# A change to a kernel

A Trainium2 kernel in raw Bass. Each change is traced through the code before it is run; then its result is given, and at the end why.

## The inputs

From the reference program:

~~~python
D_MODEL = 1024
BATCH = 1
SEQ = 256
DEPTH = 2
GRID_W = 64
CTX_LEN = 256
EPS = 1e-6
N_BRANCH = 4
BRANCH_W = 512
POOL_GROUPS = 4
POOL_GC = BRANCH_W // POOL_GROUPS
POOL_WINDOWS = (2, 4, 8, 16)
DIFF_HEADS = 4
DIFF_DH = 64
DIFF_DV = BRANCH_W // DIFF_HEADS
DIFF_QBLOCK = 128
ROPE_BASE = 10000.0
SGU_GROUPS = 4
SGU_GC = BRANCH_W // SGU_GROUPS
SGU_CHUNK = 128
NA_HEADS = 8
NA_DH = BRANCH_W // NA_HEADS
NA_WIN_R = 8
NA_WIN_C = 16
N_EXPERTS = 16
EC_CAPACITY = 2
D_EXPERT = 1024
COL_SIZES = (
    DIFF_HEADS * 2 * DIFF_DH,
    BRANCH_W,
    BRANCH_W,
    BRANCH_W,
    DIFF_HEADS * 2 * DIFF_DH,
    BRANCH_W,
    BRANCH_W,
    BRANCH_W,
    BRANCH_W,
    N_BRANCH * D_MODEL,
)
KV_COLS = sum(COL_SIZES[:4])
IN_COLS = sum(COL_SIZES)
kernel_name = "hybrid_gated_branch_dit_block"
_drawn_inputs = setup_inputs
def setup_inputs(seed: int = 0) -> dict:
    key = jax.random.key(seed)
    ks = jax.random.split(key, 24)
    nrm = lambda k, shape, s: jax.random.normal(k, shape, jnp.float32) * s
    D, L, E, F = D_MODEL, DEPTH, N_EXPERTS, D_EXPERT
    return {
        'x': nrm(ks[0], (BATCH, SEQ, D), 1.0),
        'c': nrm(ks[1], (BATCH, D), 1.0),
        'ctx': nrm(ks[2], (BATCH, CTX_LEN, D), 1.0),
        'c_ctx': nrm(ks[3], (D,), 1.0),
        'w_mod': nrm(ks[4], (L, D, 6 * D), 0.5 * D ** -0.5),
        'b_mod': nrm(ks[5], (L, 6 * D), 0.02),
        'norm1_g': 1.0 + nrm(ks[6], (L, D), 0.02),
        'norm2_g': 1.0 + nrm(ks[7], (L, D), 0.02),
        'w_in': nrm(ks[8], (L, D, IN_COLS), D ** -0.5),
        'pool_w': nrm(ks[9], (L, POOL_GROUPS, POOL_GC, POOL_GC), POOL_GC ** -0.5),
        'pool_scale': 1.0 + nrm(ks[10], (L, BRANCH_W), 0.1),
        'diff_lambda': nrm(ks[11], (L, 4, DIFF_DH), 0.1),
        'diff_subln_g': 1.0 + nrm(ks[12], (L, DIFF_DV), 0.02),
        'sgu_norm_g': 1.0 + nrm(ks[13], (L, BRANCH_W), 0.02),
        'sgu_w': nrm(ks[14], (L, SGU_GROUPS, SGU_CHUNK, SGU_CHUNK), SGU_CHUNK ** -0.5),
        'sgu_b': 1.0 + nrm(ks[15], (L, SGU_GROUPS, SGU_CHUNK), 0.1),
        'na_rpb': nrm(ks[16], (L, NA_HEADS, 2 * NA_WIN_R - 1, 2 * NA_WIN_C - 1), 0.1),
        'w_br': nrm(ks[17], (L, N_BRANCH, BRANCH_W, D), BRANCH_W ** -0.5),
        'w_out': nrm(ks[18], (L, D, D), D ** -0.5),
        'router_w': nrm(ks[19], (L, D, E), D ** -0.5),
        'moe_w1': nrm(ks[20], (L, E, D, F), D ** -0.5),
        'moe_w3': nrm(ks[21], (L, E, D, F), D ** -0.5),
        'moe_w2': nrm(ks[22], (L, E, F, D), F ** -0.5),
        'final_g': 1.0 + nrm(ks[23], (D,), 0.02),
    }
def setup_inputs(seed=0):
    import zlib
    import numpy as np
    out = dict(_drawn_inputs(seed))
    spreads = {}
    factors = {'norm1_g': 5.33,
     'norm2_g': 5.848,
     'diff_lambda': 3.451,
     'diff_subln_g': 8.0,
     'sgu_norm_g': 8.0,
     'sgu_b': 3.22,
     'na_rpb': 8.0,
     'final_g': 2.908}
    for name, (base, spread) in spreads.items():
        noise = np.random.default_rng([zlib.crc32(name.encode()), seed]).standard_normal(out[name].shape)
        drawn = base * np.exp(spread * noise) if base else spread * noise
        out[name] = __import__('jax').numpy.asarray(drawn.astype(out[name].dtype))
    for name, factor in factors.items():
        out[name] = (out[name] * factor).astype(out[name].dtype)
    return out
~~~

## The kernel

This version passes the check below. Parts that the changes do not touch are left out, as marked.

~~~python
import math
from contextlib import ExitStack
import numpy as np
import concourse.bass as bass
from concourse import mybir
D = 1024
T = 256
L = 2
GRID_W = 64
NBR = 4
E = 16
CAP = 2 * T // E
# ... lines 13 to 16 left out
KD = D // 128
MQ = 256
PQ = D // MQ
NEG = -1.0e30
NSLOT = 6
# ... lines 22 to 32 left out
OPEN, OPEN_BANKS, OPEN_MODS = 4, (0, 4, 1, 5), (6, 3)
POOL_AFTER = (("dq", 2), ("dq", 3), ("nq", 0), ("nq", 1))
NW = 4 * len(GROUPS)
NC_ALL = NW + NBR * KD + KD
MERGE_ORDER = (0, 2, 1, 3)
KV_CHUNKS = 4 * (1 + max(i for i, g in enumerate(GROUPS) if g[0] in KV))
C_ID, C_SELC, C_SELH = 0, 128, 136
# ... lines 40 to 43 left out
C_IOTA, C_MASK = 1036, 1068
C_CNT = 1132
C_ALL = C_CNT + 4 * 16
P_POOLW, P_SGUW, P_RW, P_SGUB, P_LAM = 0, 512, 1024, 1152, 1664
P_PSC, P_SUBG, P_SGUG = 1920, 1924, 1925
P_ALL = 1929
# ... lines 50 to 83 left out
        self.sem, self.per_layer = sem, per_layer
    def at(self, layer, count):
        return self.sem, sum(self.per_layer[:layer]) + count
# ... lines 87 to 95 left out
def w_units(l):
    units, later, nw, na, nt = [], [], 0, 0, 0
    for i, (name, kind, col) in enumerate(GROUPS):
        wide = name in KV or streams(l) == 2
        tiles = 4 if wide else 2
        for ch in range(4):
            q = 4 * i + ch
            if kind == "f":
                units.append(dict(kind="w", name=name, ch=ch, q=q, tokens=2 * T if wide else T,
                                  bank=OPEN_BANKS[q] if l == 0 and q < OPEN else nw % 4,
# ... lines 106 to 200 left out
def paired(v, k):
    return v.rearrange("t (j p r) -> t j r p", p=128, r=4)[:, k // 4, k % 4, :]
def build(nc, A, out):
# ... lines 204 to 209 left out
    with ctx:
        def sb(name, shape, dt=f32, where=ctx):
            return where.enter_context(nc.sbuf_tensor(name, shape, dt))
        def signal(name, *per_layer):
            return Signal(ctx.enter_context(nc.semaphore(name)), list(per_layer))
# ... lines 215 to 218 left out
        par = ring_par[:, NSLOT * 1024:NSLOT * 1024 + P_ALL]
# ... lines 220 to 235 left out
        modA = sb("modA", [128, 2, 2, KD])
        modB = sb("modB", [128, 2, 2, KD])
# ... lines 238 to 241 left out
        lgT, shT = selp[:, 0:128], selp[:, 128:256]
# ... lines 243 to 253 left out
        PS = ctx.enter_context(nc.psum_tensor("PS", [128, 8, 512], f32))
# ... lines 255 to 289 left out
        xT = xn
        def at_tile(m):
            return (m + 2) % 4
# ... lines 293 to 296 left out
        xsT = unit_of(6)[:, 0:1024].rearrange("p (a b) -> p a b", a=KD)
        hid = unit_of(6)[:, 1024:2048]
        sil = unit_of(7)[:, 1024:2048]
        toks = sil
# ... lines 301 to 303 left out
        def weighted(l, a, s):
# ... lines 305 to 309 left out
            first = 2 * s if a == 3 else 4
# ... lines 311 to 317 left out
        ident = cst[:, C_ID:C_ID + 128]
        cosT, sinT = cst[:, C_COS:C_COS + T], cst[:, C_SIN:C_SIN + T]
        iota1 = cst[:, C_IOTA:C_IOTA + CAP]
        ss, ms, rstd = small[:, 0:4], small[:, 4:8], small[:, 8:12]
# ... lines 322 to 333 left out
        at = work[:, 4:6, :]
# ... lines 335 to 337 left out
        NT = [2 * streams(l) for l in range(L)]
# ... lines 339 to 432 left out
        NM = NBR * KD
# ... lines 434 to 443 left out
        m_hi = signal("m_hi", KD, KD)
        m_lo = signal("m_lo", KD, KD)
        x_back = counter("x_back")
        mix_sum = signal("mix_sum", *[2 * n for n in NT])
        mix_gated = signal("mix_gated", *[2 * n for n in NT])
        POOL_ADDS = [(0, 1, 2, 5) if n == 4 else (0,) for n in NT]
# ... lines 450 to 456 stand in the diff
        shift_logits = signal("shift_logits", 1, 1)
        shift_spread = signal("shift_spread", 1, 1)
        shift_turned = signal("shift_turned", 1, 1)
        shift_copied = signal("shift_copied", 1, 1)
        logitsT = signal("logitsT", 1, 1)
        logitsT_copied = signal("logitsT_copied", 1, 1)
# ... lines 463 to 473 left out
        GE = [128 // (CAP * streams(l)) for l in range(L)]
        NP = [E // g for g in GE]
        def packs(name, n0, n1):
            return signal(name, n0 * NP[0], n1 * NP[1])
        sel_ready = packs("sel_ready", 2, 1)
        selg_ready = packs("selg_ready", 2, 1)
        gathered = packs("gathered", 2, 2)
# ... lines 481 to 488 stand in the diff
        h3_sum = packs("h3_sum", 1, 1)
        sil_ready = packs("sil_ready", 2, 2)
        hid_ready = packs("hid_ready", 2, 2)
        hidT_made = packs("hidT_made", 2, 2)
        hidT_act = packs("hidT_act", 1, 1)
        hidT_dve = packs("hidT_dve", 1, 1)
        y_sum = packs("y_sum", 1, 1)
        y_ready = packs("y_ready", 2, 2)
        comb_sum = packs("comb_sum", 2 * NT[0], 2 * NT[1])
        comb_x = packs("comb_x", 2 * NT[0], 2 * NT[1])
# ... lines 499 to 576 left out
        def mod_pairs(l):
            order = tr_banks(l)
            if l == 0:
                return [(s, kp, order.index((s, kp))) for kp in range(4) for s in range(2)]
            if l:
                return [(s, kp, n) for n, (s, kp) in enumerate(order)]
        def mod_bank(l, n):
# ... lines 584 to 589 stand in the diff
            if c in POOL_ADDS[l]:
                return mix_x_pool.at(l, POOL_ADDS[l].index(c) + 1)
            return mix_x_dve.at(l, DVE_ADDS[l].index(c) + 1)
        def comb_bank(l, j, h):
            return (6, 4)[h] if streams(l) == 2 else 6 + h - 2 * j
        def last_bank(j, h, s):
            return 2 * j + h if s == 0 else (6, 7, 4, 5)[2 * j + h]
# ... lines 597 to 605 left out
        def _(sync):
# ... lines 607 to 610 left out
            def load_items(lo, hi):
                for n in range(lo, hi):
# ... lines 613 to 616 left out
                    if kind == "open_mod":
# ... lines 618 to 620 left out
                        src = w_mod_v[0, :, 2 * kp:2 * kp + 2, c:c + 512]
                    elif kind == "open_w":
                        half, pair = idx // 2, idx % 2
                        dst = dst.rearrange("p (q n) -> p q n", q=2)
                        src = A["w_in"][0, 2 * pair:2 * pair + 2, :, half * 512:(half + 1) * 512].rearrange("q p n -> p q n")
                    elif kind == "mod":
                        ml, part = mod_of(l, idx // KD)
                        src = w_mod_v[ml, :, idx % KD, part * D:(part + 1) * D]
                    elif kind == "br":
                        src = A["w_br"][l, idx]
                        dst = dst[:, 0:512]
                    elif idx < NW + NM:
                        src = A["w_in"][l, idx]
                    else:
                        src = w_out_v[l, idx - NW - NM]
                    sync.dma_start(dst, src).then_inc(loaded[n % NSLOT], 16)
# ... lines 637 to 651 left out
            def spread_gates(l, n):
                ml, part = mod_of(l, n)
                NS = streams(ml)
# ... lines 655 to 659 left out
                for s in range(NS):
                    if part == 2:
                        sync.dma_start(g1b[:, s, :], row(s, 128)).then_inc(gate_loaded.sem, 16)
                    else:
                        n_ = 128 // NS
                        sync.dma_start(g2r[s * n_:(s + 1) * n_, :], row(s, n_)).then_inc(gate_loaded.sem, 16)
# ... lines 666 to 677 left out
            sync.dma_start(par[:, :], A["par"][0]).then_inc(par_loaded[0], 16)
            sync.dma_start(cst[:, C_FIRST:], A["cst"][:, C_FIRST:]).then_inc(consts_loaded, 16)
            sync.dma_start(bm[:, :, :], A["gate_bias"][0]).then_inc(gate_bias_loaded[0], 16)
            for l in range(L):
                end = max(n for n, it in enumerate(items) if it[1] == l) + 1
                late = end - NSLOT * len(late_mod(l))
                G = GE[l]
# ... lines 685 to 687 left out
                def load_slot(i, n, first, pieces=1, c=0):
# ... lines 689 to 700 left out
                    else:
                        sync.wait_ge(e_freed[s], i * G + (freed_before(l, s) + PIECES - 1 + turn))
# ... lines 703 to 711 left out
                def load_extra(n, pieces=1, c=0):
# ... lines 713 to 718 left out
                    elif e == 1:
                        sync.wait_ge(*shift_logits.at(l, 1))
# ... lines 721 to 725 left out
                def load_last():
                    for n0 in range(0, 6 * G, 2):
# ... lines 728 to 733 left out
                        for c, piece in enumerate(pieces):
                            for n in (n0, n0 + 1):
                                _, s, turn = e_place(l, n, False)
                                if c == 0:
                                    sync.wait_ge(e_freed[s], (NP[l] - 1) * G + (freed_before(l, s) + PIECES - 1 + turn))
# ... lines 739 to 786 left out
        def _(pe):
# ... lines 788 to 822 left out
            def mod_products(l, n, stationary, w, first, last):
                o = PS[:, mod_bank(l, n), 0:MQ]
                by_fours = w.rearrange("q (a p b c) -> q a b p c", a=2, b=2, c=2)
                for j in range(PQ):
                    if mod_of(l, n)[1] in (3, 4):
                        dst = o[32 * j:32 * j + 32, :].rearrange("q (p c) -> q p c", c=2)
                        src = by_fours[:, j // 2, j % 2, :, :]
                    else:
                        dst, src = o[32 * j:32 * j + 32, :], w[:, j * MQ:(j + 1) * MQ]
# ... lines 832 to 866 left out
            def open_mod(i):
# ... lines 868 to 871 left out
                for kk in range(2):
                    for jj in range(2):
                        j = 2 * kk + jj
                        o = PS[32 * j:32 * j + 32, OPEN_MODS[n], 0:MQ]
                        ins = nc.tensor.matmul(o, cond[:, 2 * kp + kk, :], w[:, kk, jj * MQ:(jj + 1) * MQ], start=(kp == 0),
# ... lines 877 to 934 left out
            for l in range(L):
                NS = streams(l)
# ... lines 937 to 945 left out
                for u in units:
# ... lines 947 to 971 left out
                    bank = PS[:, u["bank"], :]
# ... lines 973 to 1140 left out
                    output(KD - 1, m)
                def turn_rows(m):
                    pe.wait_ge(*chunk_added(l, 2 * m))
                    pe.wait_ge(*chunk_added(l, 2 * m + 1))
                    for k in range(KD):
                        i = nc.tensor.transpose(PS[:, 2 * m + k // 4, k % 4 * 128:(k % 4 + 1) * 128],
                                                paired(x[:, m, :], k), ident)
# ... lines 1148 to 1155 stand in the diff
                    return i
# ... lines 1157 to 1179 stand in the diff
                    .then_inc(shift_turned.sem, 1)
                pe.wait_ge(*logitsT_copied.at(l, 1))
                nc.tensor.transpose(PS[:, LB, 0:rows], lgT[0:rows, :], cst[0:rows, C_ID:C_ID + rows])\
                    .then_inc(logits.sem, 1)
                late = [(MS[l] - 1, k) for k in range(KD)] if late_mod(l) else []
                for n, k in late[:2]:
                    mod_chunk(l, n, k)
                keep_busy(1)
                pe.wait_ge(*aff_ready.at(l, 1))
                for j in range(2):
                    i = nc.tensor.transpose(PS[0:NS * E, 1, j * 128:(j + 1) * 128],
                                            aff[:, j, 0:NS, :].rearrange("p a b -> p (a b)"), ident)
# ... lines 1192 to 1196 left out
                for j in range(2):
                    i = nc.tensor.transpose(PS[:, 2, j * 32:j * 32 + NS * E], afR[0:NS * E, 0, j * 128:(j + 1) * 128],
                                            cst[0:NS * E, C_ID:C_ID + NS * E])
                i.then_inc(maskT_made.sem, 1)
                pe.wait_ge(*maskT_ready.at(l, 1))
                mm(PS[:, 3, 0:NS * E], cst[:, C_TRI:C_TRI + 128], msk[:, 0, 0:NS * E], True, True)
                mm(PS[:, 3, 32:32 + NS * E], cst[:, C_ONE:C_ONE + 128], msk[:, 0, 0:NS * E], True, False)
                mm(PS[:, 3, 32:32 + NS * E], cst[:, C_TRI:C_TRI + 128], msk[:, 1, 0:NS * E], False, True)\
                    .then_inc(count_made.sem, 1)
                keep_busy(2)
                G = GE[l]
                W = G * CAP
# ... lines 1209 to 1231 stand in the diff
                        ins = nc.tensor.transpose(PS[:, 6, j * 128:(j + 1) * 128], selg[:, j, :], ident)
                    ins.then_inc(combT_made.sem, 1)
                def turn_hidden(i):
                    when(hid_ready, 2, 2, i)
                    for bk in range(2):
                        for k4 in range(4):
                            k = 4 * bk + k4
                            ins = nc.tensor.transpose(PS[:, bk, k4 * 128:(k4 + 1) * 128],
                                                      paired(hid, k), ident)
                        ins.then_inc(hidT_made.sem, 1)
                def expert(i, first, last, w, between=None):
                    bank, done_ = ((0, h1_sum), (2, h3_sum), (4, y_sum))[w]
                    src = xsT if w < 2 else hidT
                    n = 2 * G * w
                    for j in range(2):
                        if j == 1 and between is not None:
                            between()
                        for two in range(0, G, 2):
                            pieces = last_pieces(l).get(n + two) if last else None
                            for g in (two, two + 1):
                                extra, s, turn_ = e_place(l, n + g, first)
                                if extra is not None:
                                    pe.wait_ge(extra_loaded[extra], 16 * (l + 1, l + 1, PIECES * (l + 1), PIECES)[extra])
                                elif pieces is None:
                                    pe.wait_ge(e_loaded[s], i * (16 * G) + 16 * (loaded_before(l, s) + in_pieces(l, s, turn_ if first else 1)
                                                                                  + turn_ + 1))
                            for kk in range(4):
                                k = 4 * j + kk
                                if pieces is not None and kk % (4 // len(pieces)) == 0:
                                    pe.wait_ge(pieces[kk * len(pieces) // 4], 32 * (l + 1))
                                for h in range(2):
                                    for g in (two, two + 1):
                                        extra, s, _ = e_place(l, n + g, first)
                                        space = espace[s] if extra is None else xspace[extra]
                                        for st in range(NS):
                                            r = st * W + g * CAP
                                            ins = nc.tensor.matmul(
                                                PS[r:r + CAP, bank + h, :], src[:, k, r:r + CAP],
                                                space[:, kk * D + h * 512:kk * D + (h + 1) * 512],
                                                start=(k == 0), stop=(k == KD - 1), tile_position=(0, r))
                                        piece = first and extra is None and n + g < ESLOT
                                        if h == 1 and (kk == 3 and not (j == 1 and g == G - 1) or kk < 3 and piece):
                                            ins.then_inc(e_freed[s] if extra is None else extra_used, 1)
                        n += G
                    ins.then_inc(done_.sem, 1)
                    when(done_, 1, 1, i)
                    extra, s, _ = e_place(l, n - 1, first)
                    pe.sem_inc(e_freed[s] if extra is None else extra_used, 1)
                def combine(i, j):
                    when(combT_ready, 1, 1, i)
                    for h in range(2):
                        if j == 0:
                            when(y_ready, 2, h + 1, i)
                        elif NS == 2:
                            when(comb_x, 2 * NT[l], 2 * (h + 1), i)
                        for st in range(NS):
# ... lines 1288 to 1296 stand in the diff
                    if not first:
                        when(comb_x, 2 * NT[l], 2 * NT[l], i - 1)
                    if not last:
                        gather(i + 1)
                    turn_hidden(i)
                    if not last:
                        turn_tokens(i + 1)
                    turn_weights(i)
                    when(hidT_act, 1, 1, i)
# ... lines 1306 to 1313 stand in the diff
                pack(NP[l] - 1, False, True)
                if l == 0:
                    when(combT_ready, 1, 1, NP[l] - 1)
                    for j in range(2):
                        for h in range(2):
                            when(y_ready, 2, h + 1, NP[l] - 1)
                            for st in range(2):
                                rows = slice(st * W, (st + 1) * W)
                                mm(PS[:, last_bank(j, h, st), :], combT[rows, j, :], ysb[rows, h * 512:(h + 1) * 512],
# ... lines 1323 to 1328 left out
        def _(act):
# ... lines 1330 to 1333 left out
            def open_high(i):
# ... lines 1335 to 1338 left out
                nc.scalar.activation(wr[:, :, 0, i % 2 * 512:i % 2 * 512 + 512],
                                     ring[:, slot, :].rearrange("p (q n) -> p q n", q=2), ACT.Copy).then_inc(w_hi.sem, 1)
            def high(l, j):
# ... lines 1342 to 1347 left out
                nc.scalar.activation(wr[:, j % 2, 0, :], ring[:, slot, :], ACT.Copy).then_inc(w_hi.sem, 1)
# ... lines 1349 to 1371 left out
            def part_modulated(l, t):
# ... lines 1373 to 1376 left out
                    for kk in range(2):
                        k = 2 * kp + kk
                        ins = nc.scalar.activation(htmp[:, t % 4, kk * T:(kk + 1) * T],
# ... lines 1380 to 1382 left out
                    ins.then_inc(tmp_act.sem, 1)
# ... lines 1384 to 1414 left out
            for l in range(L):
                NS = streams(l)
# ... lines 1417 to 1427 left out
                for u in units:
# ... lines 1429 to 1435 left out
                    bank = PS[:, u["bank"], :]
                    if u["kind"] == "pool":
                        g = u["g"]
                        act.wait_ge(*aux_sum.at(l, n_aux))
                        nc.scalar.activation(region["pz"][:, g, 0:tok], bank[:, 0:tok], ACT.Copy,
                                             scale=par[:, P_PSC + g:P_PSC + g + 1]).then_inc(w_act.sem, 1)
                        continue
                    if u["kind"] == "tile":
                        act.wait_ge(*(chunk_sum.at(l, u["q"] + 1) if u["last"] else tile_sum.at(l, u["sums"])))
# ... lines 1445 to 1449 left out
                    if u["name"] in ("su", "sv"):
                        nc.scalar.activation(o, bank[:, 0:w], ACT.Gelu_apprx_tanh).then_inc(w_act.sem, 1)
# ... lines 1452 to 1454 left out
                    elif u["name"] == "dq":
                        nc.scalar.activation(o, bank[:, 0:w], ACT.Copy, scale=0.125).then_inc(w_act.sem, 1)
                    else:
                        nc.scalar.activation(o, bank[:, 0:w], ACT.Copy).then_inc(w_act.sem, 1)
                blocks, nb = BL[l], NB[l]
                tr, tr_n = TU[l]
                def attention(i_):
                    for u in tr:
                        if u["slot"] == i_ and u["kind"] == "o":
# ... lines 1464 to 1466 left out
                            nc.scalar.activation(region["dq"][:, :, s * T + qt * 128:s * T + (qt + 1) * 128],
                                                 PS[:, 2 + u["t"] % 2, :].rearrange("p (a b) -> p a b", a=4),
                                                 ACT.Copy, scale=subg).then_inc(at_act.sem, 1)
# ... lines 1470 to 1481 left out
                    if i_ < nb:
# ... lines 1483 to 1488 left out
                        for a in range(2):
                            ins = nc.scalar.activation(p_t[:, i_ % 2, a, 0:nk], PS[:, a, 0:nk], ACT.Exp,
                                                       bias=nmx[:, i_ % 2, a:a + 1],
                                                       accum_out=rs[:, i_ % 2, a:a + 1])
                        ins.then_inc(exps.sem, 1)
                    for u in tr:
                        if u["slot"] == i_ and u["by"] == "act" and u["kind"] == "p":
# ... lines 1496 to 1501 left out
                            nc.scalar.activation(at[:, u["t"] % 2, 0:nkt * 128], PS[:, 2 + u["t"] % 2, 0:nkt * 128],
                                                 ACT.Copy).then_inc(at_act.sem, 1)
# ... lines 1504 to 1516 left out
                def projection_high(n):
# ... lines 1518 to 1524 left out
                    nc.scalar.activation(wbr(n)[:, 0, :], ring[:, slot, 0:512], ACT.Copy).then_inc(wbr_hi.sem, 1)
# ... lines 1526 to 1549 left out
                for k in range(KD):
                    act.wait_ge(*merged.at(l, NM - KD + k + 1))
                    act.wait_ge(*chunk_sum.at(l, NW + NM))
                    nc.scalar.activation(tokens_of(l, 0, k, 0, tok), mT[l][:, k, :], ACT.Copy, scale=0.5).then_inc(m_hi.sem, 1)
# ... lines 1554 to 1561 left out
                def turned_copy(m):
                    act.wait_ge(*turned_x.at(l, 2 * m + 1))
                    nc.scalar.activation(xT[:, at_tile(m), 0:512], PS[:, 2 * m, :], ACT.Copy).then_inc(turned_act.sem, 1)
                def added_square(m):
                    act.wait_ge(*chunk_added(l, 2 * m))
                    square(2 * l + 1, m, chunk_added(l, 2 * m + 1))
                if NT[l] == 4:
# ... lines 1569 to 1586 stand in the diff
                                     ACT.Copy).then_inc(shift_copied.sem, 1)
                act.wait_ge(*r_max.at(l, 1))
                nc.scalar.activation(rex[:, 0:NT[l], :], lgt[:, 0:NT[l], :], ACT.Exp).then_inc(r_exp.sem, 1)
                act.wait_ge(*logits.at(l, 1))
                act.wait_ge(*rstd_done.at(2 * l + 1, NS))
                for m in range(NT[l]):
                    nc.scalar.activation(xn[:, at_tile(m), :], x[:, m, :], ACT.Copy, scale=rstd[:, m:m + 1])\
                        .then_inc(xn_ready.sem, 1)
                def when(sig, n, k, i):
                    sem, val = sig.at(l, k)
                    act.wait_ge(sem, i * n + val)
                def token_copy(i):
                    when(gathered, 2, 1, i)
                    nc.scalar.activation(toks[:, 0:512], PS[:, 6, :], ACT.Copy).then_inc(tok_act.sem, 1)
                def pack(i, last):
# ... lines 1602 to 1612 left out
                    nc.scalar.activation(combT[:, :, :].rearrange("p a b -> p (a b)"), PS[:, 6, 0:256],
                                         ACT.Copy).then_inc(combT_ready.sem, 1)
# ... lines 1615 to 1619 left out
            for m in range(2):
# ... lines 1621 to 1623 left out
                nc.scalar.activation(o_, o_, ACT.Copy, scale=rstd[:, m:m + 1]).then_inc(fin_act, 1)
        @block.gpsimd
        def _(pool):
            steps = [0]
            def step(ins):
                steps[0] += 1
                ins.then_inc(pool_step, 1)
# ... lines 1631 to 1636 left out
            def roots(nn, *which):
                for s in which:
                    pool.wait_ge(*mean_done.at(nn, s + 1))
                    c = norm_pair(nn, s)
                    pool.tensor_tensor(rstd[:, c], ms[:, c], half[:, 0:2], ALU.pow).then_inc(rstd_done.sem, 1)
            def norm_roots(nn, n_streams):
                for s in range(n_streams):
                    pool.wait_ge(*sq_done.at(nn, 2 * s + 2))
                    c = norm_pair(nn, s)
                    inverse_root(ss[:, c], ms[:, c], rstd[:, c], 2, 1.0 / D, rstd_done.sem)
            pool.memset(cond[:, :, :], 0.0).then_inc(cond_ready, 1)
            pool.memset(half, -0.5).then_inc(half_ready, 1)
            pool.memset(rwm[:, :, KD * E:], 0.0).then_inc(half_ready, 1)
# ... lines 1650 to 1653 left out
            for l in range(L):
                NS = streams(l)
                tok = NS * T
                if l:
                    pool.wait_ge(extra_used, sum(EXTRA[:l]))
                    pool.dma_start(par[:, :], A["par"][l]).then_inc(par_loaded[l], 16)
# ... lines 1660 to 1705 left out
                for h in range(8):
                    th = tb[:, 6 * h:6 * h + 6, :]
                    ins = pool.tensor_tensor(th, th, cst[:, C_MASK:C_MASK + GRID_W].unsqueeze(1).broadcast_to([128, 6, GRID_W]),
                                             ALU.add)
                ins.then_inc(bias_masked.sem, 1)
# ... lines 1711 to 1713 left out
                for c in POOL_ADDS[l]:
# ... lines 1715 to 1717 left out
                    pool.tensor_tensor(xs_, xs_, mix_tmp(c), ALU.add).then_inc(mix_x_pool.sem, 1)
                norm_roots(2 * l + 1, NS)
            for m in range(2):
                pool.wait_ge(*mean_done.at(4, m + 1))
                pool.tensor_tensor(rstd[:, m:m + 1], ms[:, m:m + 1], half[:, 0:1], ALU.pow).then_inc(rstd_done.sem, 1)
        @block.vector
        def _(dve):
            steps = [0]
            def step(ins):
                steps[0] += 1
                ins.then_inc(dve_step, 1)
# ... lines 1729 to 1798 left out
            def mean_square(nn, s):
                dve.wait_ge(*sq_done.at(nn, 2 * s + 2))
                c = norm_pair(nn, s)
                nc.vector.tensor_scalar(ms[:, c], ss[:, c], 1.0 / D, EPS, ALU.mult, ALU.add).then_inc(mean_done.sem, 1)
# ... lines 1803 to 1815 left out
            def part_modulated(l, t):
# ... lines 1817 to 1820 left out
                    for kk in range(2):
                        k = 2 * kp + kk
                        ins = nc.vector.tensor_scalar(htmp[:, t % 4, kk * T:(kk + 1) * T],
# ... lines 1824 to 1826 left out
                    ins.then_inc(tmp_dve.sem, 1)
# ... lines 1828 to 1835 left out
            def add_last(l, places):
                for s, j, h in places:
                    dve.wait_ge(*comb_sum.at(l, 2 * NT[l] * (NP[l] - 1) + 4 * j + 2 * h + s + 1))
                    xs_ = x[:, 2 * s + j, h * 512:(h + 1) * 512]
                    nc.vector.tensor_tensor(xs_, xs_, PS[:, last_bank(j, h, s), :], ALU.add).then_inc(comb_x.sem, 1)
# ... lines 1841 to 1857 left out
            for half in range(2):
                ks = slice(4 * half, 4 * half + 4)
# ... lines 1860 to 1883 left out
            for l in range(L):
                NS = streams(l)
# ... lines 1886 to 1912 left out
                for u in units:
# ... lines 1914 to 1921 left out
                    if u.get("by") == "dve":
                        bank = PS[:, u["bank"], :]
                        if u["kind"] == "rope":
# ... lines 1925 to 1930 left out
                            nc.vector.tensor_tensor(two, two, turned, ALU.add).then_inc(w_dve.sem, 1)
                            dve.wait_ge(*w_dve.at(l, u["nth"]))
                        elif u["kind"] == "f":
# ... lines 1934 to 1942 left out
                            nc.vector.tensor_tensor(u_, u_, t_, ALU.mult).then_inc(w_dve.sem, 1)
                            dve.wait_ge(*w_dve.at(l, u["nth"]))
                        else:
                            if u["kind"] == "tile":
                                dve.wait_ge(*(chunk_sum.at(l, u["q"] + 1) if u["last"] else tile_sum.at(l, u["sums"])))
# ... lines 1948 to 1955 left out
                            elif u["name"] == "dq":
                                nc.vector.tensor_scalar(o, bank[:, 0:w], 0.125, None, ALU.mult).then_inc(w_dve.sem, 1)
                            else:
                                nc.vector.tensor_copy(o, bank[:, 0:w]).then_inc(w_dve.sem, 1)
                    if u["kind"] == "w" and u["name"] == "pz" and u["ch"] == 1:
# ... lines 1961 to 1963 left out
                        for m in range(2 * NS):
                            step(nc.vector.bn_stats(vst[:, m, :], v_[:, m, :]))
                            ins = nc.vector.bn_aggr(vmv[:, m, :], vst[:, m, :])
                        ins.then_inc(v_stats.sem, 1)
                    if u["kind"] == "w" and u["name"] == "pz" and u["ch"] == 3:
                        dve.wait_ge(*v_rstd.at(l, 1))
                        for m in range(2 * NS):
                            nc.vector.tensor_scalar(v_[:, m, :], v_[:, m, :], vmv[:, m, 0:1], vrstd[:, m:m + 1],
                                                    ALU.subtract, ALU.mult).then_inc(v_norm.sem, 1)
                blocks, nb = BL[l], NB[l]
                tr, tr_n = TU[l]
                def probabilities(i_):
# ... lines 1976 to 1983 left out
                    if 0 <= b < nb:
# ... lines 1985 to 1987 left out
                        if kind == "diff":
# ... lines 1989 to 1993 left out
                            nc.vector.scalar_tensor_tensor(out=p_t[:, b % 2, 0, 0:nk], in0=p_t[:, b % 2, 1, 0:nk],
                                                           scalar=r_[:, 1:2], in1=p_t[:, b % 2, 0, 0:nk],
                                                           op0=ALU.mult, op1=ALU.add).then_inc(probs.sem, 1)
                        else:
                            r_ = rr[:, b % 2, 0:2]
                            step(nc.vector.reciprocal(r_, rs[:, b % 2, :]))
                            for a in range(2):
                                ins = nc.vector.tensor_scalar(p_t[:, b % 2, a, 0:nk], p_t[:, b % 2, a, 0:nk], r_[:, a:a + 1],
                                                              None, ALU.mult)
                            ins.then_inc(probs.sem, 1)
                def attention(i_):
# ... lines 2005 to 2026 left out
                    if (i_ - 5) % 4 == 0 and 0 <= g < NG[l] and blocks[4 * g][0] == "diff":
# ... lines 2028 to 2032 left out
                        nc.vector.tensor_scalar(oms, oss, 1.0 / 128, EPS, ALU.mult, ALU.add).then_inc(o_mean.sem, 1)
# ... lines 2034 to 2051 left out
                for u in MERGE[l]:
# ... lines 2053 to 2058 left out
                    for e, ((what, arg), after) in enumerate(zip(events, events[1:] + [(None, None)])):
# ... lines 2060 to 2065 left out
                        elif what == "proj":
# ... lines 2067 to 2071 left out
                            first = u["p"] == 0
# ... lines 2073 to 2099 left out
                for s in range(NS):
                    ins = nc.vector.tensor_tensor(rwm[:, s, 0:KD * E].rearrange("p (k e) -> p k e", k=KD), rw, modA[:, 1, s, :].unsqueeze(2).broadcast_to([128, KD, E]),
                                                  ALU.mult)
                ins.then_inc(rw_scaled.sem, 1)
# ... lines 2104 to 2106 left out
                def turned_copy(m, h):
                    dve.wait_ge(*turned_x.at(l, 2 * m + h + 1))
                    nc.vector.tensor_copy(xT[:, at_tile(m), h * 512:(h + 1) * 512], PS[:, 2 * m + h, :])\
                        .then_inc(turned_dve.sem, 1)
                def residual(c):
# ... lines 2112 to 2114 left out
                    nc.vector.tensor_tensor(xs_, xs_, mix_tmp(c), ALU.add).then_inc(mix_x_dve.sem, 1)
                for c in range(2 * NT[l]):
# ... lines 2117 to 2119 left out
                    nc.vector.tensor_tensor(mix_tmp(c), PS[:, c, :], g1b[:, c // 4, (c % 2) * 512:(c % 2 + 1) * 512],
                                            ALU.mult).then_inc(mix_gated.sem, 1)
# ... lines 2122 to 2128 left out
                rows = 32 * NT[l]
                dve.wait_ge(*logitsT.at(l, 1))
                nc.vector.tensor_copy(lgT[0:rows, :], PS[0:rows, logits_bank(l), 0:128]).then_inc(logitsT_copied.sem, 1)
# ... lines 2132 to 2138 left out
                nc.vector.tensor_tensor(lg, lg, rconst[:, 0:NT[l], 0:E], ALU.add).then_inc(logits_ready.sem, 1)
# ... lines 2140 to 2146 left out
                nc.vector.tensor_tensor(aff[:, :, 0:NS, :].rearrange("p j s e -> p s j e"),
                                        rex[:, 0:NT[l], :].rearrange("p (s j) e -> p s j e", j=2),
                                        rinv[:, 0:NT[l]].rearrange("p (s j) -> p s j", j=2).unsqueeze(3)
                                        .broadcast_to([128, NS, 2, E]), ALU.mult).then_inc(aff_ready.sem, 1)
                RE = NS * E
                dve.wait_ge(*affT_made.at(l, 1))
                src = PS[0:RE, 1, 0:T]
                for r in range(CAP // 8):
                    step(nc.vector.max(top[0:RE, 8 * r:8 * r + 8], src))
                    step(nc.vector.match_replace(afR[0:RE, (r + 1) % 2, :], top[0:RE, 8 * r:8 * r + 8], src, -1.0))
                    src = afR[0:RE, (r + 1) % 2, :]
# ... lines 2158 to 2165 left out
                nc.vector.tensor_tensor(place[:, :, 0:NS, :].rearrange("p j s e -> p j (s e)"),
                                        PS[:, 3, 0:64].rearrange("p (j e) -> p j e", j=2)[:, :, 0:RE],
                                        msk[:, :, 0:RE], ALU.mult).then_inc(place_ready.sem, 1)
                dve.wait_ge(*place_ready.at(l, 1))
                def when(sig, n, k, i):
                    sem, val = sig.at(l, k)
                    dve.wait_ge(sem, i * n + val)
                def picks(s):
                    return selp[:, s * 2 * G * CAP:(s + 1) * 2 * G * CAP].rearrange("p (j g c) -> p j g c", j=2, g=G)
                def select(i):
                    for s in range(NS):
                        pl = place[:, :, s, ds(i * G, G)].unsqueeze(3).broadcast_to([128, 2, G, CAP])
                        io = iota1.unsqueeze(1).unsqueeze(1).broadcast_to([128, 2, G, CAP])
                        nc.vector.tensor_tensor(picks(s), pl, io, ALU.is_equal).then_inc(sel_ready.sem, 1)
                def select_weights(i):
                    when(sel_ready, NS, NS, i)
                    for s in range(NS):
                        af = aff[:, :, s, ds(i * G, G)].unsqueeze(3).broadcast_to([128, 2, G, CAP])
                        sg = selg[:, :, :].rearrange("p j (s g c) -> p j s g c", g=G, s=NS)[:, :, s, :, :]
                        nc.vector.tensor_tensor(sg, picks(s), af, ALU.mult).then_inc(selg_ready.sem, 1)
# ... lines 2186 to 2205 stand in the diff
                        for h in range(2):
                            for s in range(NS):
                                c += 1
                                when(comb_sum, 2 * NT[l], c, i)
                                xs_ = x[:, 2 * s + j, h * 512:(h + 1) * 512]
                                nc.vector.tensor_tensor(xs_, xs_, PS[:, comb_bank(l, j, h) + s, :], ALU.add)\
                                    .then_inc(comb_x.sem, 1)
                def pack(i, first, last):
                    if not first:
                        when(combT_made, 1, 1, i - 1)
# ... lines 2216 to 2219 left out
                    if not first:
                        add_combined(i - 1)
                    when(h3_sum, 1, 1, i)
                    for h in range(2):
                        when(sil_ready, 2, h + 1, i)
                        nc.vector.tensor_tensor(hid[:, h * 512:(h + 1) * 512], sil[:, h * 512:(h + 1) * 512],
                                                PS[:, 2 + h, :], ALU.mult).then_inc(hid_ready.sem, 1)
                    if not last:
                        when(hid_ready, 2, 2, i)
                        token_copy(i + 1)
                    when(hidT_made, 2, 2, i)
# ... lines 2231 to 2237 stand in the diff
                                                g2r[:, h * 512:(h + 1) * 512], ALU.mult).then_inc(y_ready.sem, 1)
                G = GE[l]
# ... lines 2240 to 2247 stand in the diff
                with dve.Fori(1, NP[l] - 1) as i:
                    pack(i, False, False)
                pack(NP[l] - 1, False, True)
                if l == L - 1:
                    add_combined(NP[l] - 1)
                    dve.wait_ge(*comb_x.at(l, 2 * NT[l] * NP[l]))
            dve.wait_ge(consts_loaded, 64)
            for m in range(2):
                nc.vector.tensor_tensor(fin_out[:, m * D:m * D + 512], x[:, m, 0:512], fin_gain[:, 0:512], ALU.mult)\
# ... lines 2257 to 2260 left out
            for m in range(2):
                dve.wait_ge(*rstd_done.at(4, m + 1))
                nc.vector.scalar_tensor_tensor(out=fin_out[:, m * D + 512:(m + 1) * D], in0=x[:, m, 512:1024],
                                               scalar=rstd[:, m:m + 1], in1=fin_gain[:, 512:1024], op0=ALU.mult,
                                               op1=ALU.mult).then_inc(fin_dve, 1)
def input_blocks(w):
    rows = w.reshape(L, KD, 128, -1).transpose(0, 2, 1, 3)
# ... lines 2268 to 2280 left out
def branch_blocks(w):
    rows = w.reshape(L, NBR, 4, 128, KD, 128)[:, list(MERGE_ORDER)]
# ... lines 2283 to 2289 left out
def layout(inputs):
# ... lines 2291 to 2294 left out
    par = np.zeros((L, 128, P_ALL), np.float32)
# ... lines 2296 to 2320 left out
    d.update(par=par, stay=stay, cst=shape_constants(), gate_bias=gate_bias, final_g=np.ascontiguousarray(wide(a["final_g"])))
# ... lines 2322 to 2333 left out
~~~

## The check

Each version is built for the chip and then run in the instruction-level simulator with its race detector on. The run must end, and the outputs must be finite and agree with the reference within bounds. A version can fail by a data race, a semaphore race, a deadlock, NaN or inf, wrong values, a read of memory that it has not written, or a refusal by the build. The simulator fills memory that was never written with NaN and refuses most reads of bytes that still belong to an earlier tile.

## Change 1, to the kernel above

~~~diff
--- before.py
+++ after.py
@@ -450,7 +450,7 @@
         DVE_ADDS = [[c for c in range(2 * n) if c not in POOL_ADDS[l]] for l, n in enumerate(NT)]
         mix_x_pool = signal("mix_x_pool", *[len(cs) for cs in POOL_ADDS])
         mix_x_dve = signal("mix_x_dve", *[len(cs) for cs in DVE_ADDS])
-        ACT_COPIES = [[m for m in range(n) if n == 2 or m != n - 2] for n in NT]
+        ACT_COPIES = [list(range(n)) for n in NT]
         turned_x = signal("turned_x", *[2 * n for n in NT])
         turned_act = signal("turned_act", *[len(ms) for ms in ACT_COPIES])
         turned_dve = signal("turned_dve", *[2 * n - len(ACT_COPIES[l]) for l, n in enumerate(NT)])
@@ -481,8 +481,8 @@
         tok_act = packs("tok_act", 1, 1)
         tok_dve = packs("tok_dve", 1, 1)
         xs_made = packs("xs_made", 2, 2)
-        xs_mul = packs("xs_mul", 4, 2)
-        xs_ready = packs("xs_ready", 4, 2)
+        xs_mul = packs("xs_mul", 2, 2)
+        xs_ready = packs("xs_ready", 2, 2)
         combT_made = packs("combT_made", 1, 1)
         combT_ready = packs("combT_ready", 1, 1)
         h1_sum = packs("h1_sum", 1, 1)
@@ -584,6 +584,8 @@
             if l == 0 and n < MOD0:
                 return 6
             return 5 if n == MS[l] - 1 else 7
+        def shift_bank(l):
+            return 0 if NT[l] == 4 else 7
         def logits_bank(l):
             return 2 if NT[l] == 4 else 4
         def chunk_added(l, c):
@@ -1148,8 +1150,8 @@
                         if k % 4 == 3:
                             i.then_inc(turned_x.sem, 1)
                 LB = logits_bank(l)
-                def quarters(bank, n, ms, weights, moving):
-                    for k in range(KD):
+                def quarters(bank, n, ms, weights, moving, ks=range(KD)):
+                    for k in ks:
                         for m in ms:
                             i = nc.tensor.matmul(PS[32 * m:32 * m + 2 * E, bank, 0:n], weights(m, k), moving(m, k),
                                                  start=(k == 0), stop=(k == KD - 1), tile_position=(0, 32 * m))
@@ -1157,23 +1159,29 @@
                 def keep_busy(n):
                     for _ in range(n):
                         mm(PS[:, 6, 0:256], ident, cst[:, C_COS:C_COS + 256], True, True)
-                def row_logits(ms):
+                def row_logits(ms, ks):
                     return quarters(LB, 128, ms, lambda m, k: rwm[:, m // 2, k * E:(k + 2) * E],
-                                    lambda m, k: xT[:, at_tile(m), k * 128:(k + 1) * 128])
+                                    lambda m, k: xT[:, at_tile(m), k * 128:(k + 1) * 128], ks)
+                def shifts():
+                    quarters(shift_bank(l), 1, range(NT[l]), lambda m, k: par[:, P_RW + k * E:P_RW + (k + 2) * E],
+                             lambda m, k: modB[:, 1, m // 2, k:k + 1]).then_inc(shift_logits.sem, 1)
                 pe.wait_ge(par_loaded[l], 16)
                 pe.wait_ge(*rw_scaled.at(l, 1))
                 if NT[l] == 2:
-                    keep_busy(3)
+                    shifts()
+                    keep_busy(1)
                 for m in range(NT[l]):
+                    if NT[l] == 4 and m == 3:
+                        pe.wait_ge(*turned_act.at(l, 1))
+                        shifts()
                     turn_rows(m)
                     if NT[l] == 2 and m == 0:
                         keep_busy(1)
-                pe.wait_ge(*turned_act.at(l, 1))
-                quarters(0, 1, range(NT[l]), lambda m, k: par[:, P_RW + k * E:P_RW + (k + 2) * E],
-                         lambda m, k: modB[:, 1, m // 2, k:k + 1]).then_inc(shift_logits.sem, 1)
-                pe.wait_ge(*turned_act.at(l, len(ACT_COPIES[l])))
-                pe.wait_ge(*turned_dve.at(l, 2 * NT[l] - len(ACT_COPIES[l])))
-                row_logits(range(NT[l])).then_inc(logitsT.sem, 1)
+                pe.wait_ge(*turned_act.at(l, NT[l]))
+                pe.wait_ge(*turned_dve.at(l, LB // 2 + 1))
+                row_logits(range(NT[l]), range(KD // 2))
+                pe.wait_ge(*turned_dve.at(l, NT[l]))
+                row_logits(range(NT[l]), range(KD // 2, KD)).then_inc(logitsT.sem, 1)
                 pe.wait_ge(*shift_spread.at(l, 1))
                 rows = 32 * NT[l]
                 nc.tensor.transpose(PS[:, 0, 0:rows], shT[0:rows, :], cst[0:rows, C_ID:C_ID + rows])\
@@ -1209,23 +1217,27 @@
                 def when(sig, n, k, i):
                     sem, val = sig.at(l, k)
                     pe.wait_ge(sem, i * n + val)
-                def gather(i):
+                def gather(i, between=None):
                     when(sel_ready, NS, NS, i)
                     for h in range(2):
                         for j in range(2):
+                            if between is not None and (h, j) == (1, 1):
+                                between()
                             for s in range(NS):
                                 m = 2 * s + j
                                 ins = nc.tensor.matmul(PS[s * W:(s + 1) * W, 6 + h, :], selp[:, m * W:(m + 1) * W],
                                                        xn[:, at_tile(m), h * 512:(h + 1) * 512], start=(j == 0), stop=(j == 1),
                                                        tile_position=(0, s * W))
                         ins.then_inc(gathered.sem, 1)
+                def turn_half(i, bk):
+                    when((tok_act, tok_dve)[bk], 1, 1, i)
+                    for k4 in range(4):
+                        ins = nc.tensor.transpose(PS[:, 2 + bk, k4 * 128:(k4 + 1) * 128],
+                                                  paired(toks, 4 * bk + k4), ident)
+                    ins.then_inc(xs_made.sem, 1)
                 def turn_tokens(i):
-                    for bk, copied in enumerate((tok_act, tok_dve)):
-                        when(copied, 1, 1, i)
-                        for k4 in range(4):
-                            ins = nc.tensor.transpose(PS[:, 2 + bk, k4 * 128:(k4 + 1) * 128],
-                                                      paired(toks, 4 * bk + k4), ident)
-                        ins.then_inc(xs_made.sem, 1)
+                    turn_half(i, 0)
+                    turn_half(i, 1)
                 def turn_weights(i):
                     when(selg_ready, NS, NS, i)
                     for j in range(2):
@@ -1288,9 +1300,13 @@
                             rows = slice(st * W, (st + 1) * W)
                             mm(PS[:, comb_bank(l, j, h) + st, :], combT[rows, j, :], ysb[rows, h * 512:(h + 1) * 512], True, True)\
                                 .then_inc(comb_sum.sem, 1)
+                def second_half(i, first):
+                    if first:
+                        turn_half(i, 1)
+                    when(xs_ready, 2, 2, i)
                 def pack(i, first, last):
-                    when(xs_ready, 2 * NS, NS, i)
-                    expert(i, first, last, 0, lambda: when(xs_ready, 2 * NS, 2 * NS, i))
+                    when(xs_ready, 2, 1, i)
+                    expert(i, first, last, 0, lambda: second_half(i, first))
                     if not first:
                         combine(i - 1, 0)
                     expert(i, first, last, 1, None if first else lambda: combine(i - 1, 1))
@@ -1306,8 +1322,7 @@
                     when(hidT_dve, 1, 1, i)
                     expert(i, first, last, 2)
                 pe.wait_ge(*xn_ready.at(2 * l + 1, NT[l]))
-                gather(0)
-                turn_tokens(0)
+                gather(0, lambda: turn_half(0, 0))
                 pack(0, True, False)
                 with pe.Fori(1, NP[l] - 1) as i:
                     pack(i, False, False)
@@ -1569,18 +1584,17 @@
                     added_square(0)
                     added_square(1)
                     added_square(2)
-                    turned_copy(0)
-                    turned_copy(1)
+                    for m in range(4):
+                        turned_copy(m)
                     added_square(3)
-                    turned_copy(3)
                 else:
                     added_square(0)
                     turned_copy(0)
+                    turned_copy(1)
                     added_square(1)
-                    turned_copy(1)
                 act.wait_ge(*shift_logits.at(l, 1))
                 rows = 32 * NT[l]
-                nc.scalar.activation(shT[0:rows, :], PS[0:rows, 0, 0:1].broadcast_to([rows, 128]), ACT.Copy)\
+                nc.scalar.activation(shT[0:rows, :], PS[0:rows, shift_bank(l), 0:1].broadcast_to([rows, 128]), ACT.Copy)\
                     .then_inc(shift_spread.sem, 1)
                 act.wait_ge(*shift_turned.at(l, 1))
                 nc.scalar.activation(rconst[:, 0:NT[l], :], PS[:, 0, 0:rows].rearrange("p (m e) -> p m e", e=2 * E),
@@ -2186,20 +2200,16 @@
                 def token_copy(i):
                     when(gathered, 2, 2, i)
                     nc.vector.tensor_copy(toks[:, 512:1024], PS[:, 7, :]).then_inc(tok_dve.sem, 1)
-                def token_modulate(i):
-                    c = 0
-                    for bk in range(2):
-                        when(xs_made, 2, bk + 1, i)
-                        for s in range(NS):
-                            n_ = G * CAP
-                            o = xsT[:, 4 * bk:4 * bk + 4, s * n_:(s + 1) * n_]
-                            src = PS[:, 2 + bk, :].rearrange("p (k s n) -> p k s n", k=4, s=NS)[:, :, s, :]
-                            ga = modA[:, 1, s, 4 * bk:4 * bk + 4].unsqueeze(2).broadcast_to([128, 4, n_])
-                            sh = modB[:, 1, s, 4 * bk:4 * bk + 4].unsqueeze(2).broadcast_to([128, 4, n_])
-                            nc.vector.tensor_tensor(o, src, ga, ALU.mult).then_inc(xs_mul.sem, 1)
-                            c += 1
-                            when(xs_mul, 2 * NS, c, i)
-                            nc.vector.tensor_tensor(o, o, sh, ALU.add).then_inc(xs_ready.sem, 1)
+                def token_modulate(i, bk):
+                    when(xs_made, 2, bk + 1, i)
+                    n_ = G * CAP
+                    o = xsT[:, 4 * bk:4 * bk + 4, :].rearrange("p k (s n) -> p k s n", s=NS)
+                    src = PS[:, 2 + bk, :].rearrange("p (k s n) -> p k s n", k=4, s=NS)
+                    ga, sh = (mod[:, 1, 0:NS, 4 * bk:4 * bk + 4].rearrange("p s k -> p k s").unsqueeze(3)
+                              .broadcast_to([128, 4, NS, n_]) for mod in (modA, modB))
+                    nc.vector.tensor_tensor(o, src, ga, ALU.mult).then_inc(xs_mul.sem, 1)
+                    when(xs_mul, 2, bk + 1, i)
+                    nc.vector.tensor_tensor(o, o, sh, ALU.add).then_inc(xs_ready.sem, 1)
                 def add_combined(i):
                     c = 0
                     for j in range(2):
@@ -2231,7 +2241,8 @@
                     nc.vector.tensor_copy(hidT[:, 4:8, :].rearrange("p a b -> p (a b)"), PS[:, 1, :])\
                         .then_inc(hidT_dve.sem, 1)
                     if not last:
-                        token_modulate(i + 1)
+                        token_modulate(i + 1, 0)
+                        token_modulate(i + 1, 1)
                     when(y_sum, 1, 1, i)
                     for h in range(2):
                         nc.vector.tensor_tensor(ysb[:, h * 512:(h + 1) * 512], PS[:, 4 + h, :],
@@ -2240,8 +2251,9 @@
                 select(0)
                 if late_mod(l):
                     mod_out(l, MS[l] - 1)
+                token_modulate(0, 0)
                 token_copy(0)
-                token_modulate(0)
+                token_modulate(0, 1)
                 if late_mod(l):
                     dve.wait_ge(*gate_loaded.at(l, NGD[l]))
                 pack(0, True, False)
~~~

### Trace

1. Diff inventory, in order.
 - ACT_COPIES becomes every m. This changes the totals of `turned_act` and `turned_dve`.
 - `xs_mul` and `xs_ready` go to 2 per pack in both layers.
 - A new `shift_bank(l)` gives bank 0 or 7.
 - `quarters` and `row_logits` take a range of k.
 - `shifts()` is moved: before all row turns when NT is 2, before the turn of m == 3 when NT is 4.
 - The waits on `turned_act` and `turned_dve` before the logits are rewritten, and the logits are split at k = 4.
 - `gather` gets a `between`; `turn_tokens` splits into `turn_half`. `pack` waits on `xs_ready` 1, then 2.
 - ACT turns its copies in a new order and reads the shift from `shift_bank(l)`.
 - DVE's `token_modulate` works on one bank for both streams at once. The opening order becomes modulate 0, copy, modulate 1.

2. Layer constants. `packs("sel_ready", 2, 1)` with NS increments per pack gives NS = 2 in layer 0 and 1 in layer 1. `NT = [2 * streams(l) ...]` is therefore [4, 2]. CAP = 2·256/16 = 32, GE = [128/64, 128/32] = [2, 4], NP = [8, 4]. `logits_bank` gives 2 in layer 0 and 4 in layer 1; `shift_bank` gives 0 and 7.

3. Signal totals after hunk 1. ACT_COPIES is [[0,1,2,3],[0,1]]. `turned_act` is [4, 2]. `turned_dve` is [2·4−4, 2·2−2] = [4, 2], where it was [5, 2]. The only printed increment of `turned_dve` is in DVE's `turned_copy(m, h)`, one per call. The calls stand in left-out lines 2122 to 2128. ACT takes `PS[:, 2 * m, :]`, the h = 0 half of its m's, so DVE is left with the four h = 1 halves in layer 0 and two in layer 1.

4. PE in layer 0, shift part. Turns of m = 0, 1, 2 fill banks 0 to 5. Then `pe.wait_ge(*turned_act.at(l, 1))` precedes `shifts()` into bank 0. Does this wait form a cycle with ACT? ACT first does `added_square(0)`, `(1)`, `(2)`, which need chunks up to 5 added, and then `turned_copy(0)`, which needs `turned_x` 2. None of these needs the turn of m = 3, so ACT reaches its first increment. That copy is bank 0's only reader, so the shift write is ordered after it. ACT's `turned_copy(3)` needs `turned_x` 8, which follows the shift. No cycle is found.

5. PE in layer 0, logits part. The waits are `turned_act.at(0, 4)` = 4 and `turned_dve.at(0, 2 // 2 + 1)` = 2, out of 4 available. The first half reads k = 0..3, columns 0 to 511 of xT, which ACT's four copies wrote. It writes bank 2, last read by ACT's copy of m = 1 and covered by the same wait. Next comes `turned_dve.at(0, 4)` = 4, and k = 4..7 reads DVE's columns. The start flag is on k = 0 only and stop on k = 7. Each m has its own 32-partition quadrant, so the groups do not clear each other's written bits. Layer 0 passes here.

6. The transpose of shT writes bank 0 after `shift_spread`, so ACT has finished reading the shift. In layer 1 the shift is in bank 7 and bank 0's earlier reader is covered by `turned_act`, provided PE gets that far.

7. Layer 0 gather and opening. In `gather(0, ...)`, the h = 0 increment of `gathered` comes before `between()` at (1, 1). ACT's `token_copy` needs `gathered` 1, so `turn_half(0, 0)` is fed. The transposes go to bank 2 while bank 7's group is open, a different bank. DVE's `token_modulate(0, 0)` waits `xs_made` 1, then `token_copy(0)` waits `gathered` 2, which PE posts right after `between`. PE then waits `xs_ready` 1 and starts w1 on k = 0..3. `second_half` turns bank 3 after `tok_dve`, and DVE supplies `xs_ready` 2. The loop closes.

8. Modulate shapes. n_ = 64 in layer 0, so 4·2·64 = 512 columns; in layer 1, 4·1·128 = 512. xsT is 8 by 128 and matches. The operands have three free dimensions, like `select`'s [128, 2, G, CAP]. One multiply and one add per bank give 2 increments per pack, agreeing with `packs("xs_mul", 2, 2)` and PE's `when(xs_ready, 2, ...)`.

9. Layer 1, before the logits. `shifts()` runs after `rw_scaled` and uses modB and bank 7. `mod_out`'s body and the earlier bank 7 readers are in left-out lines, so that ordering cannot be settled here. Turns of m = 0, 1 write banks 0 to 3. ACT does square 0, copies 0 and 1, square 1; copy 1 needs `turned_x` 4 of the layer, which PE posts without waiting for ACT.

10. Layer 1, the logits waits. `pe.wait_ge(*turned_act.at(l, NT[l]))` is 4 + 2 = 6, met by ACT's two copies. Then `pe.wait_ge(*turned_dve.at(l, LB // 2 + 1))`: LB = 4, so the count is 3, and `at` returns `sum(self.per_layer[:layer]) + count` = 4 + 3 = 7. Is there a seventh increment? Layer 0 gives 4 and layer 1 has 4 turned half-tiles, of which ACT takes 2 and DVE 2. The total is 6. `at` has no clamp. The next wait, `turned_dve.at(1, 2)`, asks for only 6, so the first wait asks for more than the layer's own declared total.

11. Could left-out lines supply it? A seventh would need DVE still to copy m = 2, h = 0 in layer 0, against the new ACT_COPIES. ACT and DVE would then both write that xT half, and layer 0's wait for 4 would no longer cover all the DVE copies. The declared totals [4, 2] speak for six.

12. Consequence. PE stops before `row_logits` of layer 1, so `logitsT` is never posted. DVE stops at `dve.wait_ge(*logitsT.at(l, 1))`. ACT passes `shift_logits` and stops at `shift_turned`, which PE posts later. Nothing left can raise `turned_dve`.

13. Weighing. The wait for 7 with 6 increments holds on every schedule and hangs layer 1. The unseen orderings of bank 7, of the xT tiles and of `load_extra` behind the earlier `shift_logits` are only possible faults. The forecast is a deadlock in layer 1.

Verdict before the run: it deadlocks (chance of passing: 4 in 100).

### Result

The version deadlocked.

~~~text
DeadlockException: Deadlock detected!
simulate(): machine quiescent with 45 timeline(s) still parked — deadlock:
  core 0 I-10704: parked on SemWait { wait: SyncWait { sync_type: semaphore, id: 211, ant_name: Some("shift_turned"), wait_mode: sem_ge_imm, wait_value: Some(2), wait_reg: None }, receive_overhead_ns: 8 }
  core 0 I-11014: parked on SemWait { wait: SyncWait { sync_type: semaphore, id: 154, ant_name: Some("mean_done"), wait_mode: sem_ge_imm, wait_value: Some(5), wait_reg: None }, receive_overhead_ns: 35 }
  core 0 I-13312: parked on SemWait { wait: SyncWait { sync_type: semaphore, id: 213, ant_name: Some("logitsT"), wait_mode: sem_ge_imm, wait_value: Some(2), wait_reg: None }, receive_overhead_ns: 7 }
  core 0 I-8149: parked on SemWait { wait: SyncWait { sync_type: semaphore, id: 208, ant_name: Some("turned_dve"), wait_mode: sem_ge_imm, wait_value: Some(7), wait_reg: None }, receive_overhead_ns: 29 }
[cut]
~~~

## Trying a fix

Step 10: `turned_dve` parks at 7, from `turned_dve.at(l, LB // 2 + 1)` with `LB` = 4, against a total of 6; step 12 explains `logitsT` and `shift_turned`. The repair must cap the count at layer 1's own 2 and leave layer 0's 2 and the split alone.

~~~diff
--- before.py
+++ after.py
@@ -1179,5 +1179,5 @@
                         keep_busy(1)
                 pe.wait_ge(*turned_act.at(l, NT[l]))
-                pe.wait_ge(*turned_dve.at(l, LB // 2 + 1))
+                pe.wait_ge(*turned_dve.at(l, min(LB // 2 + 1, NT[l])))
                 row_logits(range(NT[l]), range(KD // 2))
                 pe.wait_ge(*turned_dve.at(l, NT[l]))
~~~

Layer 0 still waits for 2; layer 1 now waits for 4 + 2 = 6, which DVE's two copies supply without needing the logits. The first half of the logits then has all its columns through `turned_act`. The cap adds no cycle. What remains is code the hang hid: the early shift in bank 7 of layer 1, whose earlier readers are partly unseen, and the one-stream modulate. Layer 0 already ran the common parts, so passing is likely. Chance of passing: 86 in 100.

The patched version passed the check.

The run confirms that the capped count, 6 in layer 1, is reachable; the patched version was not run on a chip. The hang is cured with more order than the first half's reads need. "The repair must cap" is too strong: the first half reads only columns that ACT copied, so those reads need no wait on `turned_dve`, and deleting the wait would end the hang as well. Whether its write of bank 4 in layer 1 is ordered without that wait rests on left-out lines. The sentence that counts the early shift among "code the hang hid" is also wrong: PE had issued `shifts()` of layer 1 before it parked, and ACT had passed `shift_logits` and was parked at `shift_turned`. "leave layer 0's 2 and the split alone" fails for layer 1, where both halves now wait for both DVE copies and that overlap is given up.

## Why change 1 failed

A wait must not ask for more increments than its signal can receive before that wait has passed. Before the change the count was `2 * NT[l] - len(ACT_COPIES[l])`, the same expression as the declared total, so it followed every layer. A chip would hang too: the Trainium skill's page on debugging hangs lists unsatisfiable semaphore waits as a cause.

The trace in hindsight. The forecast was right, and by the reported cause. Step 10 decided it, with the totals of step 3 and the consequence in step 12. Steps 4 and 9 misstate three counts: ACT's `turned_copy` waits on `turned_x.at(l, 2 * m + 1)`, so in layer 0 copy 0 needs 1 and not 2, copy 3 needs 7 and not 8, and in layer 1 copy 1 needs 3 of the layer and not 4. The conclusions of both steps stand, because the seventh post still follows the shift and PE posts the third without waiting for ACT. Steps 3 and 11 rested on DVE's calls in left-out lines; the parked wait shows that the extra increment did not come. The failing run also got past layer 0's logits, which fits steps 4 and 5. The doubts of steps 9 and 13 about bank 7, the xT tiles and `load_extra` were not settled by the deadlock; the patched version keeps those lines and passed the simulator, which settles nothing about the chip.

To carry over. When a change alters a signal's increments, or a wait whose count is a formula, evaluate the count for every layer. Compare it with the layer's declared total and with the increments that can really come before the wait has passed.
